# A change to a kernel

A Trainium2 kernel in Tile for eight cores. Each change is traced through the code before it is run; then its result is given, and at the end why.

## The inputs

From the reference program:

~~~python
D_MODEL = 1024
BATCH = 1
SEQ = 1024
DEPTH = 1
MEM_LEN = 256
C_CONV = D_MODEL
CONV_WIDTH = 31
SB_HEADS = 16
SB_HEAD_DIM = D_MODEL // SB_HEADS
D_ATT = SB_HEADS * SB_HEAD_DIM
N_BRANCHES = 2
D_IN = 2 * C_CONV + 3 * D_ATT + N_BRANCHES * D_MODEL
Q_BLOCK = 128
XA_HEADS = 4
XA_HEAD_DIM = D_MODEL // XA_HEADS
PEER_HEADS = 8
PEER_KEYS = 128
PEER_EXPERTS = PEER_KEYS * PEER_KEYS
PEER_QDIM = 256
PEER_HALF = PEER_QDIM // 2
PEER_TOPK = 16
TOK_BLOCK = 128
EPS = 1e-6
kernel_name = "hybrid_conv_stickbreak_peer_block"
_drawn_inputs = setup_float32
def setup_float32(seed: int = 0) -> dict:
    key = jax.random.key(0)
    ks = jax.random.split(key, 26)
    def nrm(k, shape, scale):
        return jax.random.normal(k, shape, jnp.float32) * scale
    def gain(k, shape):
        return 1.0 + 0.01 * jax.random.normal(k, shape, jnp.float32)
    L = DEPTH
    return {
        "x": nrm(ks[0], (BATCH, SEQ, D_MODEL), 1.0),
        "mem": nrm(ks[1], (BATCH, MEM_LEN, D_MODEL), 1.0),
        "norm_mix_g": gain(ks[2], (L, D_MODEL)),
        "w_in": nrm(ks[3], (L, D_MODEL, D_IN), D_MODEL ** -0.5),
        "b_gate": nrm(ks[4], (L, N_BRANCHES * D_MODEL), 0.1),
        "conv_dw_w": nrm(ks[5], (L, CONV_WIDTH, C_CONV), CONV_WIDTH ** -0.5),
        "conv_dw_b": nrm(ks[6], (L, C_CONV), 0.02),
        "conv_ln_g": gain(ks[7], (L, C_CONV)),
        "conv_ln_b": nrm(ks[8], (L, C_CONV), 0.02),
        "w_conv_out": nrm(ks[9], (L, C_CONV, D_MODEL), C_CONV ** -0.5),
        "w_attn_out": nrm(ks[10], (L, D_ATT, D_MODEL), D_ATT ** -0.5),
        "w_out": nrm(ks[11], (L, D_MODEL, D_MODEL), D_MODEL ** -0.5),
        "norm_xattn_g": gain(ks[12], (L, D_MODEL)),
        "norm_mem_g": gain(ks[13], (L, D_MODEL)),
        "w_xq": nrm(ks[14], (L, D_MODEL, D_MODEL), D_MODEL ** -0.5),
        "w_xkv": nrm(ks[15], (L, D_MODEL, 2 * D_MODEL), D_MODEL ** -0.5),
        "w_xo": nrm(ks[16], (L, D_MODEL, D_MODEL), D_MODEL ** -0.5),
        "norm_ffn_g": gain(ks[17], (L, D_MODEL)),
        "w_peer_q": nrm(ks[18], (L, D_MODEL, PEER_HEADS * PEER_QDIM), D_MODEL ** -0.5),
        "peer_sub_keys": nrm(ks[19], (L, 2, PEER_KEYS, PEER_HALF), PEER_HALF ** -0.5),
        "peer_u": nrm(ks[20], (L, PEER_EXPERTS, D_MODEL), D_MODEL ** -0.5),
        "peer_v": nrm(ks[21], (L, PEER_EXPERTS, D_MODEL), PEER_HEADS ** -0.5),
        "norm_final_g": gain(ks[22], (D_MODEL,)),
    }
def setup_float32(seed=0):
    import zlib
    import numpy as np
    out = dict(_drawn_inputs(seed))
    spreads = {}
    factors = {'norm_mix_g': 4.025,
     'conv_ln_g': 5.307,
     'conv_ln_b': 3.843,
     'norm_xattn_g': 8.0,
     'norm_mem_g': 8.0,
     'norm_ffn_g': 26.352,
     'norm_final_g': 31.792}
    for name, (base, spread) in spreads.items():
        noise = np.random.default_rng([zlib.crc32(name.encode()), seed]).standard_normal(out[name].shape)
        drawn = base * np.exp(spread * noise) if base else spread * noise
        out[name] = __import__('jax').numpy.asarray(drawn.astype(out[name].dtype))
    for name, factor in factors.items():
        out[name] = (out[name] * factor).astype(out[name].dtype)
    return out
def setup_inputs():
    return {k: jnp.asarray(v).astype(jnp.bfloat16) for k, v in setup_float32(0).items()}
~~~

## The kernel

This version passes the check below. Parts that the changes do not touch are left out, as marked.

~~~python
import random
import concourse.bass as bass
from concourse import mybir
from concourse.masks import make_identity
DT = mybir.dt
F32, BF, HF = DT.float32, DT.bfloat16, DT.float16
AL = mybir.AluOpType
AF = mybir.ActivationFunctionType
AX = mybir.AxisListType
RG = [list(range(8))]
CORES = ("core_a", "core_b", "hbm")
EPS = 1e-6
# ... lines 13 to 20 left out
NPE, NPO = 8, 6
LIFE = {
    "xn": (16384, 0, 0), "xh": (16384, 0, 2), "xl": (16384, 0, 2),
    "wq": (2048, 0, 1), "wk": (2048, 0, 1), "wv": (2048, 0, 1),
    "wa": (2048, 0, 1), "wg": (2048, 0, 1), "wc": (2048, 0, 2), "wt": (2048, 0, 2),
    "rbc": (4096, 0, 2), "diag": (NPE * 256, 0, 3),
    "memn": (4096, 0, 2), "wxk": (2048, 0, 2), "wxv": (2048, 0, 2),
    "mh": (4096, 2, 2), "ml": (4096, 2, 2), "kv32": (2048, 2, 2), "rmb": (1024, 2, 2),
    "kvs": (2048, 2, 4), "kvall": (16384, 4, 9),
    "t0": (4096, 1, 2), "t1": (4096, 1, 2), "t2": (4096, 1, 2),
    "qh": (2048, 1, 4), "ql": (2048, 1, 4), "kh": (2048, 1, 4), "kl": (2048, 1, 4),
    "vh": (2048, 1, 4), "vl": (2048, 1, 4),
    "b0": (4096, 2, 4), "b1": (4096, 2, 4), "c0": (4128, 2, 4), "c1": (4128, 2, 4),
    "w0": (2048, 2, 4), "w1": (2048, 2, 4), "w2": (2048, 2, 4), "w3": (2048, 2, 4),
# ... lines 35 to 58 stand in the diff
}
def _pack(order, limit):
    pos = {}
    for n in order:
        sz, s, e = LIFE[n]
        sz = (sz + 31) // 32 * 32
        busy = sorted((pos[m], pos[m] + (LIFE[m][0] + 31) // 32 * 32) for m in pos
# ... lines 66 to 85 left out
def kernel(tc, ins, outs):
    nc = tc.nc
    V, S, G, PE, SY = nc.vector, nc.scalar, nc.gpsimd, nc.tensor, nc.sync
    pid = nc.partition_id()
# ... lines 90 to 93 left out
    with tc.sbuf_pool(name="cst", bufs=1) as cp, tc.sbuf_pool(name="main", bufs=1) as mp, \
            tc.psum_pool(name="pb", bufs=3) as pb, tc.psum_pool(name="psm", bufs=2) as psm:
        def T(n, shape, dt):
            return mp.tile(shape, dt, name=n + "_t", tag=n, offset=pos[n])
        def big(dt=F32, w=1024):
            return pb.tile([128, w], dt, name="big", tag="big")
        def sm(dt=F32, w=512):
            return psm.tile([128, w], dt, name="sm", tag="sm")
# ... lines 102 to 107 left out
        def coll(*x):
            colls(x)
        A2A = "R p S f -> S p R f"
        AG = "R p f -> S p R f"
        def bc(ap, n):
            return ap.unsqueeze(1).to_broadcast([128, n, ap.shape[-1]])
        def bl_(ap, n):
            return ap.unsqueeze(2).to_broadcast([128, ap.shape[1], n])
        xn = T("xn", [128, 8, 1024], BF)
        vn0 = cp.tile([8, 128], BF, name="vn0")
        S.dma_start(out=vn0[:], in_=ins["norm_mix_g"][0].rearrange("(a b) -> a b", b=128))
# ... lines 119 to 132 left out
        wq = wslice("wq", 2048)
        wk = wslice("wk", 3072)
# ... lines 135 to 146 left out
        DWW, DWB, BG0, BG1, GMEM, GXA, GFFN, LNG, LNB, GFIN = 0, 31, 32, 33, 34, 42, 50, 58, 66, 74
        xo = T("xo", [128, 1024], BF)
        SY.dma_start(out=xo[:], in_=ins["x"][0, bass.ds(pid * 128, 128), :])
        memn = T("memn", [128, 2, 1024], BF)
        SY.dma_start(out=memn[:], in_=ins["mem"][0].rearrange("(a p) d -> p a d", p=128))
        wkv_ = ins["w_xkv"][0].rearrange("(k p) n -> p k n", p=128)
        wxk = T("wxk", [128, 8, 128], BF)
        SY.dma_start(out=wxk[:], in_=wkv_[:, :, bass.ds(pid * 128, 128)])
        wxv = T("wxv", [128, 8, 128], BF)
        SY.dma_start(out=wxv[:], in_=wkv_[:, :, bass.ds(pid * 128 + 1024, 128)])
        wc = wslice("wc", 5120)
        wt = wslice("wt", 6144)
        skn = cp.tile([128, 2, 128], BF, name="skn")
        SY.dma_start(out=skn[:], in_=ins["peer_sub_keys"][0].rearrange("a n c -> n a c"))
        def wfull(n, src):
            w = T(n, [128, 8, 1024], BF)
            SY.dma_start(out=w[:], in_=src.rearrange("(k p) n -> p k n", p=128))
            return w
        idf = cp.tile([128, 128], F32, name="idf")
        make_identity(nc, idf[:])
        idb = cp.tile([128, 128], BF, name="idb")
        V.tensor_copy(idb[:], idf[:])
        idh = cp.tile([128, 128], HF, name="idh")
        V.tensor_copy(idh[:], idf[:])
        onb = cp.tile([128, 128], BF, name="onb")
        V.memset(onb[:], 1.0 / 1024)
        zero = cp.tile([128, 1], F32, name="zero")
        V.memset(zero[:], 0.0)
        epsT = cp.tile([128, 1], F32, name="epsT")
        V.memset(epsT[:], EPS)
        msk = cp.tile([128, 128], BF, name="msk")
        V.memset(msk[:], 0.0)
        G.affine_select(out=msk[:], in_=msk[:], pattern=[[-1, 128]], compare_op=AL.is_gt, fill=-1e30, base=0, channel_multiplier=1)
        ioi = cp.tile([128, 128], DT.int32, name="ioi")
# ... lines 181 to 188 stand in the diff
        V.tensor_copy(gmx[:], pv[:, 0:8])
        xh = T("xh", [128, 8, 1024], HF)
        xl = T("xl", [128, 8, 1024], HF)
        for k in range(8):
            ps = sm(BF, 1024) if k % 2 else big(BF, 2048)
            for t in range(8):
                PE.transpose(ps[:, t * 128:(t + 1) * 128], xn[:, t, k * 128:(k + 1) * 128], idb[:])
            S.activation(xh[:, k, :], ps[:, 0:1024], AF.Copy, scale=gmx[:, k:k + 1])
            V.scalar_tensor_tensor(xl[:, k, :], ps[:, 0:1024], gmx[:, k:k + 1], xh[:, k, :], AL.mult, AL.subtract)
        ssq = cp.tile([128, 8], F32, name="ssq")
        junk = cp.tile([128, 1024], BF, name="junk")
        for t in range(8):
            S.activation(junk[:], xn[:, t, :], AF.Square, accum_out=ssq[:, t:t + 1])
        rst = cp.tile([128, 8], F32, name="rst")
        S.activation(rst[:], ssq[:], AF.Sqrt, scale=1.0 / 1024, bias=epsT[:])
        V.reciprocal(rst[:], rst[:])
        def gemm1(w, lo=True):
            ps = big()
            for hf in range(2):
                sl = slice(hf * 512, hf * 512 + 512)
                for k in range(8):
                    PE.matmul(ps[:, sl], w[:, k, :], xh[:, k, sl], start=(k == 0), stop=(k == 7 and not lo))
                    if lo:
                        PE.matmul(ps[:, sl], w[:, k, :], xl[:, k, sl], start=False, stop=(k == 7))
# ... lines 213 to 220 left out
        pv = sm(BF, 1024)
        PE.transpose(pv[:, 0:90], vn[:, :], idb[0:90, 0:90])
        vT = cp.tile([128, 90], F32, name="vT")
        V.tensor_copy(vT[:], pv[:, 0:90])
        rbc = T("rbc", [128, 1024], F32)
        for hf in range(2):
            pr = sm()
            for t in range(4):
                tt = hf * 4 + t
                PE.matmul(pr[:, t * 128:(t + 1) * 128], rst[:, tt:tt + 1].to_broadcast([128, 128]), idf[:], start=True, stop=True)
            S.activation(rbc[:, hf * 512:hf * 512 + 512], pr[:], AF.Copy)
# ... lines 232 to 245 stand in the diff
        S.activation(tg[:], tg[:], AF.Sigmoid)
        V.tensor_tensor(tg[:], tg[:], rbc[:], AL.mult)
        u = T("u", [128, 1056], HF)
        V.memset(u[:, 0:30], 0.0)
        u32 = T("u32", [128, 1056], F32)
# ... lines 251 to 258 stand in the diff
            for k in range(8):
                PE.matmul(pvv[:, sl], xh[:, k, sl], wv[:, k, :], start=(k == 0), stop=False)
                PE.matmul(pvv[:, sl], xl[:, k, sl], wv[:, k, :], start=False, stop=(k == 7))
        v32 = tmp()
        V.tensor_tensor(v32[:].rearrange("p (a b) -> p a b", b=128), pvv[:].rearrange("p (a b) -> p a b", b=128),
                        bl_(rst[:], 128), AL.mult)
        vh = T("vh", [128, 8, 128], HF)
        S.activation(vh[:].rearrange("p a b -> p (a b)"), v32[:], AF.Copy)
        vl = T("vl", [128, 8, 128], HF)
        G.tensor_tensor(vl[:].rearrange("p a b -> p (a b)"), v32[:], vh[:].rearrange("p a b -> p (a b)"), AL.subtract)
        Wc = wfull("Wc", ins["w_conv_out"][0])
        ps = sm(BF, 1024)
        for k in range(8):
            PE.transpose(ps[:, k * 128:(k + 1) * 128], xo[:, k * 128:(k + 1) * 128], idb[:])
        xT = T("xT", [128, 1024], BF)
        S.activation(xT[:], ps[:], AF.Copy)
        skT = cp.tile([128, 2, 128], BF, name="skT")
        ps = sm(BF, 1024)
        for a in range(2):
            PE.transpose(ps[:, a * 128:(a + 1) * 128], skn[:, a, :], idb[:])
        V.tensor_copy(skT[:].rearrange("p a b -> p (a b)"), ps[:, 0:256])
        kvs = T("kvs", [128, 1024], BF)
        def mem_a():
            mh = T("mh", [128, 8, 256], BF)
            ml = T("ml", [128, 8, 256], BF)
            for kk in range(2):
                ps = sm(BF, 1024)
                for k4 in range(4):
                    for a in range(2):
                        k = kk * 4 + k4
                        PE.transpose(ps[:, k4 * 256 + a * 128:k4 * 256 + a * 128 + 128], memn[:, a, k * 128:(k + 1) * 128], idb[:])
                for k4 in range(4):
# ... lines 291 to 301 left out
        def mem_b(mh, ml, rsm):
            prm = sm()
            for a in range(2):
                PE.matmul(prm[:, a * 128:(a + 1) * 128], rsm[:, a:a + 1].to_broadcast([128, 128]), idf[:], start=True, stop=True)
# ... lines 306 to 308 left out
            pk = sm()
            for k in range(8):
                PE.matmul(pk[:, 0:256], wxk[:, k, :], mh[:, k, :], start=(k == 0), stop=False)
                PE.matmul(pk[:, 0:256], wxk[:, k, :], ml[:, k, :], start=False, stop=(k == 7))
            V.tensor_tensor(kv32[:, 0, :], pk[:, 0:256], rmb[:], AL.mult)
            pk2 = sm()
            for a in range(2):
                for k in range(8):
                    PE.matmul(pk2[:, a * 128:(a + 1) * 128], mh[:, k, a * 128:(a + 1) * 128], wxv[:, k, :], start=(k == 0), stop=False)
                    PE.matmul(pk2[:, a * 128:(a + 1) * 128], ml[:, k, a * 128:(a + 1) * 128], wxv[:, k, :], start=False, stop=(k == 7))
            V.tensor_tensor(kv32[:, 1, :].rearrange("p (a b) -> p a b", b=128), pk2[:, 0:256].rearrange("p (a b) -> p a b", b=128),
                            bl_(rsm[:], 128), AL.mult)
            kvv = kvs[:].rearrange("p (a h n) -> p a h n", a=2, h=2)
            V.tensor_copy(kvv[:, :, 0, :], kv32[:])
            V.tensor_tensor(kvv[:, :, 1, :], kv32[:], kvv[:, :, 0, :], AL.subtract)
        snd1 = T("snd1", [128, 8, 3, 128], F32)
        def gate(gi, w, col):
            ps = gemm1(w, False)
            tg = tmp()
            V.tensor_tensor(tg[:], ps[:], rbc[:], AL.mult)
            S.activation(snd1[:, :, 1 + gi, :], tg[:].rearrange("p (a b) -> p a b", b=128), AF.Sigmoid, bias=vT[:, col:col + 1])
        ya = T("ya", [128, 1024], F32)
        yb = T("yb", [128, 1024], F32)
        yc = T("yc", [128, 1024], F32)
        def conv_v(j0, j1):
            for j in range(NPE + NPO + j0, min(31, NPE + NPO + j1)):
                wj = vT[:, DWW + j:DWW + j + 1]
                if j == NPE + NPO:
# ... lines 337 to 349 stand in the diff
                for j in range(NPE):
                    PE.matmul(ps[:, hf * 512:hf * 512 + 512], diag[:, j, :], u[:, j + hf * 512:j + hf * 512 + 512],
                              start=(j == 0), stop=(j == NPE - 1))
            return ps
        cts = []
        for n in range(2):
            c = T("c%d" % n, [128, 1032], F32)
            V.memset(c[:, 1024:1025], 1.0)
            cts.append(c)
        snd2 = T("snd2", [128, 8, 128], F32)
        HS = (slice(0, 64), slice(64, 128))
        def qk(i):
            n = 128 * (i + 1)
            qs = slice(i * 128, i * 128 + 128)
            zs = [big(), big()]
            for c0 in range(0, n, 512):
                c1 = min(n, c0 + 512)
                cs = slice(c0, c1)
                for m, (qq, kk) in enumerate(((qh, kh), (qh, kl), (ql, kh))):
                    for h in range(2):
                        PE.matmul(zs[h][:, cs], qq[HS[h], qs], kk[HS[h], cs], start=(m == 0), stop=(m == 2 and c1 < n))
            for h in range(2):
                PE.matmul(zs[h][:, n - 128:n], idb[:], msk[:], start=False, stop=True)
            return zs
        def chain(i, zs):
            n = 128 * (i + 1)
            ws = []
            for h in range(2):
                b = T("b%d" % h, [128, 1024], F32)
                S.activation(b[:, 0:n], zs[h][:, 0:n], AF.Sigmoid, scale=-0.125)
                c = cts[h]
# ... lines 381 to 387 stand in the diff
            n = 128 * (i + 1)
            wTs = []
            for h in range(2):
                pt = sm(HF, 1024)
                for j in range(i + 1):
                    PE.transpose(pt[:, j * 128:(j + 1) * 128], ws[h][:, j * 128:(j + 1) * 128], idh[:])
                wT = T("T%d" % h, [128, 1024], HF)
                S.activation(wT[:, 0:n], pt[:, 0:n], AF.Copy)
                wTs.append(wT)
            po = sm()
            for j in range(i + 1):
                for m, vv in enumerate((vh, vl)):
                    for h in range(2):
                        PE.matmul(po[HS[h], 0:128], vv[:, j, HS[h]], wTs[h][:, j * 128:(j + 1) * 128],
                                  start=(j == 0 and m == 0), stop=(j == i and m == 1))
            V.tensor_copy(snd2[:, i, :], po[:, 0:128])
        def un_load(e):
# ... lines 405 to 446 stand in the diff
        coll(rcv2[:], snd2[:], "rearrange", A2A)
        uT = T("uT", [128, 8, 2048], BF)
        def u_prep(e):
            un = uns[e]
            ps = sm(BF, 1024)
            for k in range(8):
                PE.transpose(ps[:, k * 128:(k + 1) * 128], un[:, k * 128:(k + 1) * 128], idb[:])
            o = uT[:, :, e * 128:(e + 1) * 128]
            i_ = ps[:].rearrange("p (a b) -> p a b", b=128)
            if e % 2:
                V.tensor_copy(o, i_)
            else:
# ... lines 459 to 483 stand in the diff
        yh = T("ah", [128, 8, 128], HF)
        V.tensor_copy(yh[:], y)
        ps = sm()
        colsum(yh[:], ps, slice(0, 128))
        colsum(ysq[:], ps, slice(128, 256))
        st = cp.tile([128, 3, 128], F32, name="st")
        V.tensor_copy(st[:, 0, :], ps[:, 0:128])
        V.tensor_tensor(st[:, 1, :], st[:, 0, :], st[:, 0, :], AL.mult)
# ... lines 492 to 590 stand in the diff
        ge = [T("ge%d" % h, [128, 16, 512], BF) for h in range(2)]
        def a_unit(n):
            h, e = n // 8, n % 8 * 2
            ps = big()
            for e2 in range(2):
                for k in range(8):
                    PE.matmul(ps[:, e2 * 512:e2 * 512 + 512], uT[:, k, (e + e2) * 128:(e + e2 + 1) * 128],
                              h3all[:, :, k, h * 64:h * 64 + 64], start=(k == 0), stop=(k == 7))
            S.activation(ge[h][:, e:e + 2, :].rearrange("p e t -> p (e t)"), ps[:], AF.Gelu_apprx_tanh)
        NA = 11
        for n in range(NA):
            a_unit(n)
        TV = cp.tile([128, 16, 16], F32, name="TV")
        TI = cp.tile([128, 16, 16], DT.uint32, name="TI")
        for g in range(16):
            V.max(TV[:, g, 0:8], sc[:, g, :])
            V.max_index(TI[:, g, 0:8], TV[:, g, 0:8], sc[:, g, :])
# ... lines 608 to 615 stand in the diff
        V.tensor_tensor(cand[:], TVv[:, :, 0, :].unsqueeze(3).to_broadcast([128, 8, 16, 16]),
                        TVv[:, :, 1, :].unsqueeze(2).to_broadcast([128, 8, 16, 16]), AL.add)
        BV = cp.tile([128, 8, 16], F32, name="BV")
        BI = cp.tile([128, 8, 16], DT.uint32, name="BI")
        for h in range(8):
            ch = cand[:, h].rearrange("p a b -> p (a b)")
            V.max(BV[:, h, 0:8], ch)
            V.max_index(BI[:, h, 0:8], BV[:, h, 0:8], ch)
            V.match_replace(ch, BV[:, h, 0:8], ch, -3e38)
            V.max(BV[:, h, 8:16], ch)
            V.max_index(BI[:, h, 8:16], BV[:, h, 8:16], ch)
        AR = cp.tile([128, 8, 16], DT.uint32, name="AR")
# ... lines 628 to 686 stand in the diff
                o = ge[h][:, e:e + 4, :].rearrange("p e (r t) -> p e r t", r=8)
                V.tensor_tensor(o, o, Gr[h][:, :, e:e + 4, :].rearrange("p r e t -> p e r t"), AL.mult)
        def v_part(h, q):
            snd = T("s%d%d" % (h, q), [128, 8, 4, 64], BF)
            for d2 in range(2):
                ps = big()
                for dd in range(2):
                    d = q * 4 + d2 * 2 + dd
                    for e in range(16):
                        PE.matmul(ps[:, dd * 512:dd * 512 + 512], Vw[:, e, d * 128:(d + 1) * 128], ge[h][:, e, :],
                                  start=(e == 0), stop=(e == 15))
                S.activation(snd[:, :, d2 * 2:d2 * 2 + 2, :].rearrange("p r d t -> p d r t"),
                             ps[:].rearrange("p (d r t) -> p d r t", d=2, r=8), AF.Copy)
            rc = T("r%d%d" % (h, q), [128, 8, 4, 64], BF)
            coll(rc[:].rearrange("p r d t -> p r (d t)"), snd[:].rearrange("p r d t -> p r (d t)"), "rearrange", A2A)
            return rc
        def finish(h, rcs):
            ps = sm()
            for q in range(2):
                for r in range(8):
                    PE.matmul(ps[:, q * 256:q * 256 + 256], idb[:], rcs[q][:, r, :, :].rearrange("p d t -> p (d t)"),
                              start=(r == 0), stop=(r == 7))
            x3 = T("x3%d" % h, [128, 8, 64], F32)
            V.tensor_tensor(x3[:], ps[:].rearrange("p (d t) -> p d t", t=64), x2[:, :, h * 64:h * 64 + 64], AL.add)
            sq = T("sq%d" % h, [128, 8, 64], BF)
            S.activation(sq[:], x3[:], AF.Square)
            xg_ = T("xg%d" % h, [128, 8, 64], F32)
            V.tensor_tensor(xg_[:], x3[:], bl_(vT[:, GFIN:GFIN + 8], 64), AL.mult)
            pf = sm()
            for d in range(8):
                PE.matmul(pf[0:64, 0:1], sq[:, d, :], onb[:, 0:1], start=(d == 0), stop=(d == 7))
# ... lines 718 to 720 left out
            pt = big()
# ... lines 722 to 737 left out
~~~

## The check

Each version is built for the chip and then run in the instruction-level simulator with its race detector on. The run must end, and the outputs must be finite and agree with the reference within bounds. A version can fail by a data race, a semaphore race, a deadlock, NaN or inf, wrong values, a read of memory that it has not written, or a refusal by the build. The simulator fills memory that was never written with NaN and refuses most reads of bytes that still belong to an earlier tile. Tile gives a tile its slot at its first write; tiles of one tag take their slots in the order in which the code first writes them, while other ready work may be reordered; a deadlock over slots is found when the kernel is built.

## Change 1, to the kernel above

~~~diff
--- before.py
+++ after.py
@@ -35,24 +35,25 @@
     "T0": (2048, 2, 4), "T1": (2048, 2, 4),
     "snd2": (4096, 2, 5), "u": (2112, 1, 3), "u32": (4224, 1, 3), "ya": (4096, 1, 3), "yb": (4096, 1, 3), "yc": (4096, 1, 3),
     "snd1": (12288, 2, 4), "rcv1": (12288, 4, 8), "rcv2": (4096, 5, 8),
-    "Wc": (16384, 1, 7), "Wa": (16384, 3, 8), "Wo": (16384, 3, 8),
-    "Wxq": (16384, 4, 9), "Wxo": (16384, 7, 10), "Wpq0": (16384, 8, 11), "Wpq1": (16384, 9, 11),
+    "Wc": (16384, 1, 7), "Wa": (16384, 2, 8), "Wo": (16384, 3, 8),
+    "Wxq": (16384, 4, 9), "Wxo": (16384, 7, 10),
     "xo": (2048, 0, 1), "xT": (2048, 1, 8),
     "un0": (2048, 4, 6), "un1": (2048, 4, 6), "un2": (2048, 4, 6), "un3": (2048, 4, 6),
     "uT": (32768, 5, 13),
     "k0": (4096, 5, 11), "k1": (4096, 5, 11), "k2": (4096, 5, 11), "k3": (4096, 5, 11),
-    "ah": (2048, 5, 10), "al": (2048, 5, 10), "bh": (2048, 7, 10), "bl": (2048, 7, 10),
+    "ah": (2048, 5, 11), "al": (2048, 5, 11), "bh": (2048, 7, 11), "bl": (2048, 7, 11),
     "x1": (4096, 8, 10), "p": (2048, 9, 10), "pT": (2048, 9, 10),
     "x2": (4096, 10, 16), "h3": (2048, 10, 11), "h3all": (16384, 10, 13),
-    "pq": (4096, 11, 12), "sc": (8192, 11, 12),
+    "wpo": (4096, 2, 3), "wpT": (4096, 3, 4), "Wps": (4096, 4, 9), "Wpa": (32768, 9, 11),
+    "sc": (8192, 11, 12),
     "Vw": (32768, 11, 15),
     "ge0": (16384, 12, 15), "ge1": (16384, 12, 15),
     "Gs0": (16384, 13, 14), "Gs1": (16384, 13, 14), "Gr0": (16384, 13, 15), "Gr1": (16384, 14, 15),
     "s00": (4096, 15, 16), "s01": (4096, 15, 16), "s10": (4096, 15, 16), "s11": (4096, 15, 16),
     "r00": (4096, 15, 16), "r01": (4096, 15, 16), "r10": (4096, 15, 16), "r11": (4096, 15, 16),
-    "cand": (8192, 12, 12), "eq1": (8192, 12, 12), "eq2": (8192, 12, 12),
-    "sel": (1536, 12, 13), "selT": (1536, 13, 13),
-    "oA0": (2048, 13, 13), "oA1": (2048, 13, 13), "oB0": (2048, 13, 13), "oB1": (2048, 13, 13),
+    "cand": (8192, 12, 12), "eq1": (4096, 12, 12), "eq2": (4096, 12, 12),
+    "sel": (768, 12, 13), "selT": (1536, 13, 13),
+    "oA0": (4096, 13, 13), "oA1": (4096, 13, 13), "oB0": (4096, 13, 13), "oB1": (4096, 13, 13),
     "x30": (2048, 15, 16), "x31": (2048, 15, 16), "xg0": (2048, 15, 16), "xg1": (2048, 15, 16),
     "sq0": (1024, 15, 16), "sq1": (1024, 15, 16),
     "os0": (2048, 15, 16), "os1": (2048, 15, 16), "oa0": (16384, 15, 16), "oa1": (16384, 15, 16),
@@ -181,8 +182,6 @@
         G.iota(ioi[:], [[1, 128]], base=0, channel_multiplier=0)
         ioh = cp.tile([128, 128], HF, name="ioh")
         V.tensor_copy(ioh[:], ioi[:])
-        io16 = cp.tile([128, 16], F32, name="io16")
-        V.tensor_copy(io16[:], ioi[:, 0:16])
         pv = sm(BF, 1024)
         PE.transpose(pv[:, 0:8], vn0[:, :], idb[0:8, 0:8])
         gmx = cp.tile([128, 8], F32, name="gmx")
@@ -232,14 +231,14 @@
         diag = T("diag", [128, NPE, 128], HF)
         for j in range(NPE):
             G.tensor_scalar(diag[:, j, :], idh[:], vT[:, DWW + j:DWW + j + 1], None, AL.mult)
-        def hilo(w, nh, nl):
+        def hilo(w, nh, nl, eng):
             ps = gemm1(w)
             q32 = tmp()
             V.tensor_tensor(q32[:], ps[:], rbc[:], AL.mult)
             h = T(nh, [128, 1024], BF)
             S.activation(h[:], q32[:], AF.Copy)
             l = T(nl, [128, 1024], BF)
-            G.tensor_tensor(l[:], q32[:], h[:], AL.subtract)
+            eng.tensor_tensor(l[:], q32[:], h[:], AL.subtract)
             return h, l
         tg = tmp()
         V.tensor_tensor(tg[:], psg[:], rbc[:], AL.mult)
@@ -251,8 +250,8 @@
         V.memset(u32[:, 0:30], 0.0)
         V.tensor_tensor(u32[:, 30:1054], psa[:], tg[:], AL.mult)
         S.activation(u[:, 30:1054], u32[:, 30:1054], AF.Copy)
-        qh, ql = hilo(wq, "qh", "ql")
-        kh, kl = hilo(wk, "kh", "kl")
+        qh, ql = hilo(wq, "qh", "ql", G)
+        kh, kl = hilo(wk, "kh", "kl", V)
         pvv = big()
         for t in range(8):
             sl = slice(t * 128, t * 128 + 128)
@@ -337,13 +336,33 @@
                     V.tensor_scalar(ya[:], u32[:, j:j + 1024], wj, vT[:, DWB:DWB + 1], AL.mult, AL.add)
                 else:
                     V.scalar_tensor_tensor(ya[:], u32[:, j:j + 1024], wj, ya[:], AL.mult, AL.add)
-        for j in range(NPE, NPE + NPO):
-            wj = vT[:, DWW + j:DWW + j + 1]
-            if j == NPE:
-                G.tensor_scalar(yb[:], u32[:, j:j + 1024], wj, None, AL.mult)
-            else:
-                G.tensor_scalar(yc[:], u32[:, j:j + 1024], wj, None, AL.mult)
-                G.tensor_tensor(yb[:], yb[:], yc[:], AL.add)
+        def conv_g(j0, j1):
+            for j in range(NPE + j0, min(NPE + NPO, NPE + j1)):
+                wj = vT[:, DWW + j:DWW + j + 1]
+                if j == NPE:
+                    G.tensor_scalar(yb[:], u32[:, j:j + 1024], wj, None, AL.mult)
+                else:
+                    G.tensor_scalar(yc[:], u32[:, j:j + 1024], wj, None, AL.mult)
+                    G.tensor_tensor(yb[:], yb[:], yc[:], AL.add)
+        wpo = T("wpo", [128, 8, 256], BF)
+        SY.dma_start(out=wpo[:], in_=ins["w_peer_q"][0].rearrange("(k p) n -> p k n", p=128)[:, :, bass.ds(pid * 256, 256)])
+        Wa = wfull("Wa", ins["w_attn_out"][0])
+        def wp_prep():
+            wpT = T("wpT", [128, 2, 1024], BF)
+            for g in range(2):
+                ps = sm(BF, 1024)
+                for k in range(8):
+                    PE.transpose(ps[:, k * 128:(k + 1) * 128], wpo[:, k, g * 128:(g + 1) * 128], idb[:])
+                S.activation(wpT[:, g, :], ps[:], AF.Copy)
+            Wps = T("Wps", [128, 8, 2, 128], HF)
+            for g in range(2):
+                for k4 in range(2):
+                    ps = sm()
+                    for k in range(4):
+                        PE.matmul(ps[:, k * 128:(k + 1) * 128], wpT[:, g, (k4 * 4 + k) * 128:(k4 * 4 + k + 1) * 128], skT[:, g, :],
+                                  start=True, stop=True)
+                    S.activation(Wps[:, k4 * 4:k4 * 4 + 4, g, :], ps[:].rearrange("p (a b) -> p a b", b=128), AF.Copy)
+            return Wps
         def conv_p():
             ps = big()
             for hf in range(2):
@@ -381,7 +400,7 @@
                 V.tensor_tensor_scan(c[:, 1024 - n:1024][:, ::-1], b[:, 0:n][:, ::-1],
                                      zero[:].to_broadcast([128, n]), 1.0, AL.mult, AL.add)
                 w = T("w%d" % (2 * (i % 2) + h), [128, 1024], HF)
-                V.tensor_tensor(w[:, 0:n], c[:, 1025 - n:1025], c[:, 1024 - n:1024], AL.subtract)
+                G.tensor_tensor(w[:, 0:n], c[:, 1025 - n:1025], c[:, 1024 - n:1024], AL.subtract)
                 ws.append(w)
             return ws
         def tp(i, ws):
@@ -405,42 +424,41 @@
             un = T("un%d" % (e % 4), [128, 1024], BF)
             SY.dma_start(out=un[:], in_=ins["peer_u"][0, e * 128:(e + 1) * 128, :])
             return un
-        mm = None
         prev = None
-        rcv1 = kvall = None
+        conv_g(0, 2)
         for i in reversed(range(8)):
             if i == 4:
-                Wa = wfull("Wa", ins["w_attn_out"][0])
                 Wo = wfull("Wo", ins["w_out"][0])
             ws = chain(i, qk(i))
             if i == 7:
                 mm = mem_a()
-                conv_v(0, 2)
+                conv_v(0, 3)
             if i == 6:
                 mem_b(*mm)
-                conv_v(2, 5)
+                conv_v(3, 7)
+                conv_g(2, 4)
             if i == 5:
                 gate(0, wc, BG0)
                 gate(1, wt, BG1)
-                conv_v(5, 8)
+                conv_v(7, 11)
+                conv_g(4, 6)
             if i == 4:
-                conv_v(8, 12)
-            if i == 3:
                 psc_ = conv_p()
-                conv_v(12, 17)
+                conv_v(11, 17)
             if prev is not None:
                 tp(i + 1, prev)
-            if i == 3:
+            if i == 4:
                 V.tensor_tensor(ya[:], ya[:], yb[:], AL.add)
                 V.tensor_tensor(snd1[:, :, 0, :], psc_[:].rearrange("p (a b) -> p a b", b=128),
                                 ya[:].rearrange("p (a b) -> p a b", b=128), AL.add)
-            if i == 2:
+            if i == 3:
+                Wps = wp_prep()
                 rcv1 = T("rcv1", [128, 8, 3, 128], F32)
                 kvall = T("kvall", [128, 8, 1024], BF)
                 colls((rcv1[:].rearrange("p r a f -> p r (a f)"), snd1[:].rearrange("p r a f -> p r (a f)"), "rearrange", A2A),
                       (kvall[:], kvs[:], "repeat", AG))
+                uns = [un_load(e) for e in range(4)]
                 Wxq = wfull("Wxq", ins["w_xq"][0])
-                uns = [un_load(e) for e in range(4)]
             prev = ws
         tp(0, prev)
         rcv2 = T("rcv2", [128, 8, 128], F32)
@@ -459,25 +477,34 @@
                 S.activation(o, i_, AF.Copy)
             if e + 4 < 16:
                 uns.append(un_load(e + 4))
-        def gemmT(W, acts):
+        HK = (slice(0, 4), slice(4, 8))
+        def gemmT(W, acts, mid=None):
             ps = big()
-            for d in range(8):
-                ds_ = slice(d * 128, d * 128 + 128)
-                m = [(k, a) for k in range(8) for a in acts]
-                for n_, (k, a) in enumerate(m):
-                    PE.matmul(ps[:, ds_], W[:, k, ds_], a[:, k, :], start=(n_ == 0), stop=(n_ == len(m) - 1))
+            for half in range(2):
+                for kc in range(2):
+                    for d in range(half * 4, half * 4 + 4):
+                        ds_ = slice(d * 128, d * 128 + 128)
+                        m = [(k, a) for k in range(kc * 4, kc * 4 + 4) for a in acts]
+                        for n_, (k, a) in enumerate(m):
+                            PE.matmul(ps[:, ds_], W[:, k, ds_], a[:, k, :], start=(kc == 0 and n_ == 0),
+                                      stop=(kc == 1 and n_ == len(m) - 1))
+                if half == 0 and mid is not None:
+                    mid()
             return ps
         def colsum(ap, ps, sl):
             for k in range(8):
                 PE.matmul(ps[:, sl], onb[:], ap[:, k, :], start=(k == 0), stop=(k == 7))
         def r3(ap):
             return ap.rearrange("p (a b) -> p a b", b=128)
-        def split(src, nh, nl, dt):
-            h = T(nh, [128, 8, 128], dt)
-            S.activation(h[:], src, AF.Copy)
-            l = T(nl, [128, 8, 128], dt)
-            V.tensor_tensor(l[:], src, h[:], AL.subtract)
-            return [h, l]
+        class Split:
+            def __init__(self, nh, nl, dt):
+                self.h = T(nh, [128, 8, 128], dt)
+                self.l = T(nl, [128, 8, 128], dt)
+            def put(self, src, k):
+                S.activation(self.h[:, k, :], src[:, k, :], AF.Copy)
+                V.tensor_tensor(self.l[:, k, :], src[:, k, :], self.h[:, k, :], AL.subtract)
+            def both(self):
+                return [self.h, self.l]
         y = rcv1[:, :, 0, :]
         ysq = T("k0", [128, 8, 128], BF)
         S.activation(ysq[:], y, AF.Square)
@@ -492,99 +519,122 @@
         V.tensor_tensor(st[:, 2, :], ps[:, 128:256], st[:, 1, :], AL.subtract)
         S.activation(st[:, 2, :], st[:, 2, :], AF.Sqrt, bias=epsT[:])
         V.reciprocal(st[:, 2, :], st[:, 2, :])
-        yc = T("k1", [128, 8, 128], F32)
-        V.tensor_tensor(yc[:], y, bc(st[:, 0, :], 8), AL.subtract)
-        V.tensor_tensor(yc[:], yc[:], bc(st[:, 2, :], 8), AL.mult)
+        ycn = T("k1", [128, 8, 128], F32)
+        V.tensor_tensor(ycn[:], y, bc(st[:, 0, :], 8), AL.subtract)
+        V.tensor_tensor(ycn[:], ycn[:], bc(st[:, 2, :], 8), AL.mult)
         sy = T("k2", [128, 8, 128], F32)
-        for k in range(8):
-            S.activation(sy[:, k, :], yc[:, k, :], AF.Silu, scale=vT[:, LNG + k:LNG + k + 1], bias=vT[:, LNB + k:LNB + k + 1])
-        sys_ = split(sy[:], "ah", "al", HF)
-        for e in range(16):
+        sp = Split("ah", "al", HF)
+        for c in HK:
+            for k in range(c.start, c.stop):
+                S.activation(sy[:, k, :], ycn[:, k, :], AF.Silu, scale=vT[:, LNG + k:LNG + k + 1], bias=vT[:, LNB + k:LNB + k + 1])
+            sp.put(sy, c)
+        pco = gemmT(Wc, sp.both())
+        gco = T("k3", [128, 8, 128], F32)
+        for c in HK:
+            V.tensor_tensor(gco[:, c, :], r3(pco[:])[:, c, :], rcv1[:, c, 1, :], AL.mult)
+        for e in range(8):
             u_prep(e)
-        pco = gemmT(Wc, sys_)
         Wxo = wfull("Wxo", ins["w_xo"][0])
-        gco = T("k3", [128, 8, 128], F32)
-        V.tensor_tensor(gco[:], r3(pco[:]), rcv1[:, :, 1, :], AL.mult)
-        Wpq = [wfull("Wpq0", ins["w_peer_q"][0][:, 0:1024])]
-        pao = gemmT(Wa, split(rcv2[:], "bh", "bl", HF))
+        sp = Split("bh", "bl", HF)
+        for c in HK:
+            sp.put(rcv2, c)
+        pao = gemmT(Wa, sp.both())
+        for e in range(8, 16):
+            u_prep(e)
         mix = T("k0", [128, 8, 128], F32)
-        V.tensor_tensor(mix[:], r3(pao[:]), rcv1[:, :, 2, :], AL.mult)
-        V.tensor_tensor(mix[:], mix[:], gco[:], AL.add)
+        sp = Split("ah", "al", HF)
+        for c in HK:
+            V.tensor_tensor(mix[:, c, :], r3(pao[:])[:, c, :], rcv1[:, c, 2, :], AL.mult)
+            V.tensor_tensor(mix[:, c, :], mix[:, c, :], gco[:, c, :], AL.add)
+            sp.put(mix, c)
         dump("mix", mix[:])
-        px = gemmT(Wo, split(mix[:], "ah", "al", HF))
+        px = gemmT(Wo, sp.both())
         x1 = T("x1", [128, 8, 128], F32)
-        V.tensor_tensor(x1[:], r3(px[:]), r3(xT[:]), AL.add)
+        xg = T("k1", [128, 8, 128], F32)
+        sq = T("k2", [128, 8, 128], BF)
+        sp = Split("bh", "bl", BF)
+        for c in HK:
+            V.tensor_tensor(x1[:, c, :], r3(px[:])[:, c, :], r3(xT[:])[:, c, :], AL.add)
+            V.tensor_tensor(xg[:, c, :], x1[:, c, :], bl_(vT[:, GXA:GXA + 8], 128)[:, c, :], AL.mult)
+            sp.put(xg, c)
+            S.activation(sq[:, c, :], x1[:, c, :], AF.Square)
         dump("x1", x1[:])
-        Wpq.append(wfull("Wpq1", ins["w_peer_q"][0][:, 1024:2048]))
-        def rmsT(x, n):
-            sq = T(n, [128, 8, 128], BF)
-            S.activation(sq[:], x, AF.Square)
+        Wpa = T("Wpa", [128, 8, 8, 256], HF)
+        coll(Wpa[:].rearrange("p r k n -> p r (k n)"), Wps[:].rearrange("p k g n -> p (k g n)"), "repeat", AG)
+        def rms_bc(sq):
             ps = sm()
             colsum(sq[:], ps, slice(0, 128))
             r = cp.tile([128, 128], F32, name="rms", tag="rms")
             S.activation(r[:], ps[:, 0:128], AF.Sqrt, bias=epsT[:])
             V.reciprocal(r[:], r[:])
             return r
-        xg = T("k1", [128, 8, 128], F32)
-        V.tensor_tensor(xg[:], x1[:], bl_(vT[:, GXA:GXA + 8], 128), AL.mult)
-        hl = split(xg[:], "bh", "bl", BF)
-        r1 = rmsT(x1[:], "k2")
-        pxq = gemmT(Wxq, hl)
+        r1 = []
+        pxq = gemmT(Wxq, sp.both(), mid=lambda: r1.append(rms_bc(sq)))
         xq = T("k3", [128, 8, 128], F32)
-        V.tensor_tensor(xq[:], r3(pxq[:]), bc(r1[:], 8), AL.mult)
-        xqh, xql = split(xq[:], "ah", "al", BF)
+        sp = Split("ah", "al", BF)
         psc = big()
-        for hh in range(4):
-            o = psc[:, hh * 256:(hh + 1) * 256]
-            for k2 in range(2):
-                k = hh * 2 + k2
-                PE.matmul(o, xqh[:, k, :], kvall[:, k, 0:256], start=(k2 == 0), stop=False)
-                PE.matmul(o, xql[:, k, :], kvall[:, k, 0:256], start=False, stop=False)
-                PE.matmul(o, xqh[:, k, :], kvall[:, k, 256:512], start=False, stop=(k2 == 1))
+        pxo = big()
         mx = cp.tile([128, 3, 4], F32, name="mx")
-        V.tensor_reduce(mx[:, 0, :], psc[:].rearrange("p (a b) -> p a b", b=256), AX.X, AL.max)
-        V.tensor_scalar(mx[:, 1, :], mx[:, 0, :], -1.0 / 16, None, AL.mult)
-        ex = T("k0", [128, 4, 256], F32)
-        for hh in range(4):
-            S.activation(ex[:, hh, :], psc[:, hh * 256:(hh + 1) * 256], AF.Exp, scale=1.0 / 16, bias=mx[:, 1, hh:hh + 1],
-                         accum_out=mx[:, 2, hh:hh + 1])
-        V.reciprocal(mx[:, 2, :], mx[:, 2, :])
-        p = T("p", [128, 4, 256], HF)
-        V.tensor_tensor(p[:], ex[:], bl_(mx[:, 2, :], 256), AL.mult)
-        ps = sm(HF, 1024)
-        for a in range(8):
-            PE.transpose(ps[:, a * 128:(a + 1) * 128], p[:, a // 2, (a % 2) * 128:(a % 2) * 128 + 128], idh[:])
+        ex = T("p", [128, 4, 256], HF)
         pT = T("pT", [128, 8, 128], HF)
-        V.tensor_copy(pT[:].rearrange("p a b -> p (a b)"), ps[:])
-        pxo = big()
-        for d in range(8):
-            o = pxo[:, d * 128:(d + 1) * 128]
-            for a in range(2):
-                PE.matmul(o, kvall[:, d, 512 + a * 128:640 + a * 128], pT[:, (d // 2) * 2 + a, :], start=(a == 0), stop=False)
-                PE.matmul(o, kvall[:, d, 768 + a * 128:896 + a * 128], pT[:, (d // 2) * 2 + a, :], start=False, stop=(a == 1))
         xoh = T("bh", [128, 8, 128], HF)
-        S.activation(xoh[:], r3(pxo[:]), AF.Copy)
+        for c in HK:
+            V.tensor_tensor(xq[:, c, :], r3(pxq[:])[:, c, :], bc(r1[0][:], 4), AL.mult)
+            sp.put(xq, c)
+            for hh in range(c.start // 2, c.stop // 2):
+                o = psc[:, hh * 256:(hh + 1) * 256]
+                for k2 in range(2):
+                    k = hh * 2 + k2
+                    PE.matmul(o, sp.h[:, k, :], kvall[:, k, 0:256], start=(k2 == 0), stop=False)
+                    PE.matmul(o, sp.l[:, k, :], kvall[:, k, 0:256], start=False, stop=False)
+                    PE.matmul(o, sp.h[:, k, :], kvall[:, k, 256:512], start=False, stop=(k2 == 1))
+                V.tensor_reduce(mx[:, 0, hh:hh + 1], o, AX.X, AL.max)
+                V.tensor_scalar(mx[:, 1, hh:hh + 1], mx[:, 0, hh:hh + 1], -1.0 / 16, None, AL.mult)
+                S.activation(ex[:, hh, :], o, AF.Exp, scale=1.0 / 16, bias=mx[:, 1, hh:hh + 1], accum_out=mx[:, 2, hh:hh + 1])
+                V.reciprocal(mx[:, 2, hh:hh + 1], mx[:, 2, hh:hh + 1])
+                dg = cp.tile([128, 128], HF, name="dg%d" % hh)
+                V.tensor_scalar(dg[:], idh[:], mx[:, 2, hh:hh + 1], None, AL.mult)
+                pt = sm()
+                for a in range(2):
+                    PE.matmul(pt[:, a * 128:(a + 1) * 128], ex[:, hh, a * 128:(a + 1) * 128], dg[:], start=True, stop=True)
+                V.tensor_copy(pT[:, hh * 2:hh * 2 + 2, :], r3(pt[:, 0:256]))
+                for d in (2 * hh, 2 * hh + 1):
+                    o = pxo[:, d * 128:(d + 1) * 128]
+                    for a in range(2):
+                        PE.matmul(o, kvall[:, d, 512 + a * 128:640 + a * 128], pT[:, hh * 2 + a, :], start=(a == 0), stop=False)
+                        PE.matmul(o, kvall[:, d, 768 + a * 128:896 + a * 128], pT[:, hh * 2 + a, :], start=False, stop=(a == 1))
+            S.activation(xoh[:, c, :], r3(pxo[:])[:, c, :], AF.Copy)
         px = gemmT(Wxo, [xoh])
         x2 = T("x2", [128, 8, 128], F32)
-        V.tensor_tensor(x2[:], r3(px[:]), x1[:], AL.add)
+        xg = T("k1", [128, 8, 128], F32)
+        sq = T("k2", [128, 8, 128], BF)
+        xgh = T("ah", [128, 8, 128], HF)
+        for c in HK:
+            V.tensor_tensor(x2[:, c, :], r3(px[:])[:, c, :], x1[:, c, :], AL.add)
+            S.activation(sq[:, c, :], x2[:, c, :], AF.Square)
+            V.tensor_tensor(xg[:, c, :], x2[:, c, :], bl_(vT[:, GFFN:GFFN + 8], 128)[:, c, :], AL.mult)
+            V.tensor_copy(xgh[:, c, :], xg[:, c, :])
         dump("x2", x2[:])
-        xg = T("k1", [128, 8, 128], F32)
-        V.tensor_tensor(xg[:], x2[:], bl_(vT[:, GFFN:GFFN + 8], 128), AL.mult)
-        r2 = rmsT(x2[:], "k2")
+        r2 = rms_bc(sq)
         h3 = T("h3", [128, 8, 128], HF)
         V.tensor_tensor(h3[:], xg[:], bc(r2[:], 8), AL.mult)
         h3all = T("h3all", [128, 8, 8, 128], HF)
         coll(h3all[:].rearrange("p r k t -> p r (k t)"), h3[:].rearrange("p k t -> p (k t)"), "repeat", AG)
-        pq = T("pq", [128, 16, 128], HF)
-        for a in range(2):
-            ps = gemmT(Wpq[a], [h3])
-            S.activation(pq[:, a * 8:(a + 1) * 8, :], r3(ps[:]), AF.Copy)
+        pr2 = sm()
+        for k in range(8):
+            PE.matmul(pr2[:, 0:1], sq[:, k, :], onb[:, 0:1], start=(k == 0), stop=(k == 7))
+        r2t = cp.tile([128, 1], F32, name="r2t")
+        S.activation(r2t[:], pr2[:, 0:1], AF.Sqrt, bias=epsT[:])
+        V.reciprocal(r2t[:], r2t[:])
         sc = T("sc", [128, 16, 128], F32)
         for a in range(2):
             ps = big()
-            for g in range(8):
-                PE.matmul(ps[:, g * 128:(g + 1) * 128], pq[:, a * 8 + g, :], skT[:, g % 2, :], start=True, stop=True)
-            S.activation(sc[:, a * 8:(a + 1) * 8, :], r3(ps[:]), AF.Copy)
+            for r in range(4):
+                for k in range(8):
+                    PE.matmul(ps[:, r * 256:(r + 1) * 256], xgh[:, k, :], Wpa[:, a * 4 + r, k, :], start=(k == 0), stop=(k == 7))
+                if r % 2:
+                    g0 = a * 8 + (r - 1) * 2
+                    S.activation(sc[:, g0:g0 + 4, :], r3(ps[:, (r - 1) * 256:(r + 1) * 256]), AF.Copy, scale=r2t[:])
         dump("sc", sc[:])
         Vw = T("Vw", [128, 16, 1024], BF)
         SY.dma_start(out=Vw[:], in_=ins["peer_v"][0].rearrange("(e p) d -> p e d", p=128))
@@ -608,8 +658,8 @@
             V.match_replace(sc[:, g, :], TV[:, g, 0:8], sc[:, g, :], -3e38)
             V.max(TV[:, g, 8:16], sc[:, g, :])
             V.max_index(TI[:, g, 8:16], TV[:, g, 8:16], sc[:, g, :])
-        TF = cp.tile([128, 16, 16], F32, name="TF")
-        G.tensor_copy(TF[:], TI[:])
+        TF = cp.tile([128, 16, 16], HF, name="TF")
+        V.tensor_copy(TF[:], TI[:])
         cand = T("cand", [128, 8, 16, 16], F32)
         TVv = TV[:].rearrange("p (h a) k -> p h a k", a=2)
         TFv = TF[:].rearrange("p (h a) k -> p h a k", a=2)
@@ -628,59 +678,73 @@
         BR = cp.tile([128, 8, 16], DT.uint32, name="BR")
         V.tensor_scalar(AR[:], BI[:], 4, None, AL.logical_shift_right)
         V.tensor_scalar(BR[:], BI[:], 15, None, AL.bitwise_and)
-        ARf = cp.tile([128, 8, 16], F32, name="ARf")
-        BRf = cp.tile([128, 8, 16], F32, name="BRf")
-        V.tensor_copy(ARf[:], AR[:])
-        V.tensor_copy(BRf[:], BR[:])
-        sel = T("sel", [128, 3, 128], F32)
+        sel = T("sel", [128, 3, 128], HF)
         shp = [128, 8, 16, 16]
-        for a, rk in enumerate((ARf, BRf)):
-            eng = V if a == 0 else G
-            eq = T("eq%d" % (a + 1), shp, F32)
-            V.tensor_tensor(eq[:], rk[:].unsqueeze(3).to_broadcast(shp),
-                              io16[:].unsqueeze(1).unsqueeze(1).to_broadcast(shp), AL.is_equal)
-            eng.tensor_tensor(eq[:], eq[:], TFv[:, :, a, :].unsqueeze(2).to_broadcast(shp), AL.mult)
-            V.tensor_reduce(sel[:, a, :], eq[:].rearrange("p h k a -> p (h k) a"), AX.X, AL.add)
-        gt = sel[:, 2, :].rearrange("p (h k) -> p h k", k=16)
-        V.tensor_tensor(gt, BV[:], BV[:, :, 0:1].to_broadcast([128, 8, 16]), AL.subtract)
-        S.activation(gt, gt, AF.Exp)
+        for a, rk in enumerate((AR, BR)):
+            rp = cp.tile([128, 128, 2], HF, name="rp%d" % a)
+            V.tensor_copy(rp[:], rk[:].rearrange("p h k -> p (h k)").unsqueeze(2).to_broadcast([128, 128, 2]))
+            eq = T("eq%d" % (a + 1), [128, 128, 16], HF)
+            b4 = [128, 128, 8, 2]
+            V.tensor_tensor(eq[:].rearrange("p n (a b) -> p n a b", b=2), rp[:].unsqueeze(2).to_broadcast(b4),
+                            ioh[:, 0:16].rearrange("p (a b) -> p a b", b=2).unsqueeze(1).to_broadcast(b4), AL.is_equal)
+            e4 = eq[:].rearrange("p (h k) a -> p h k a", h=8)
+            V.tensor_tensor(e4, e4, TFv[:, :, a, :].unsqueeze(2).to_broadcast(shp), AL.mult)
+            for wd in (8, 4, 2):
+                V.tensor_tensor(eq[:, :, 0:wd], eq[:, :, 0:wd], eq[:, :, wd:2 * wd], AL.add)
+            V.tensor_tensor(sel[:, a, :], eq[:, :, 0], eq[:, :, 1], AL.add)
+        gt = cp.tile([128, 8, 16], F32, name="gt")
+        V.tensor_tensor(gt[:], BV[:], BV[:, :, 0:1].to_broadcast([128, 8, 16]), AL.subtract)
+        S.activation(gt[:], gt[:], AF.Exp)
         gs = cp.tile([128, 8], F32, name="gs")
-        V.tensor_reduce(gs[:], gt, AX.X, AL.add)
+        V.tensor_reduce(gs[:], gt[:], AX.X, AL.add)
         V.reciprocal(gs[:], gs[:])
-        V.tensor_tensor(gt, gt, bl_(gs[:], 16), AL.mult)
+        V.tensor_tensor(sel[:, 2, :].rearrange("p (h k) -> p h k", k=16), gt[:], bl_(gs[:], 16), AL.mult)
         dump("sel", sel[:])
-        ps = sm()
+        ps = sm(HF, 1024)
         for a in range(3):
-            PE.transpose(ps[:, a * 128:(a + 1) * 128], sel[:, a, :], idf[:])
-        selT = T("selT", [128, 3, 128], F32)
-        V.tensor_copy(selT[:].rearrange("p a b -> p (a b)"), ps[:, 0:384])
+            PE.transpose(ps[:, a * 128:(a + 1) * 128], sel[:, a, :], idh[:])
+        selT = T("selT", [128, 384, 2], HF)
+        V.tensor_copy(selT[:], ps[:, 0:384].unsqueeze(2).to_broadcast([128, 384, 2]))
         Gs = [T("Gs%d" % h, [128, 128, 64], HF) for h in range(2)]
         Gr = []
+        NT = 16
+        b4 = [128, NT, 64, 2]
+        iob = ioh[:].rearrange("p (a b) -> p a b", b=2).unsqueeze(1).to_broadcast(b4)
         def g_unit(n):
-            t0 = n * 8
-            oA = T("oA%d" % (n % 2), [128, 8, 128], HF)
-            oB = T("oB%d" % (n % 2), [128, 8, 128], HF)
-            for j in range(8):
-                t = t0 + j
-                V.tensor_scalar(oA[:, j, :], ioh[:], selT[:, 0, t:t + 1], None, AL.is_equal)
-                V.tensor_scalar(oB[:, j, :], ioh[:], selT[:, 1, t:t + 1], selT[:, 2, t:t + 1], AL.is_equal, AL.mult)
-            ps = big()
-            for j in range(8):
-                PE.matmul(ps[:, j * 128:(j + 1) * 128], oB[:, j, :], oA[:, j, :], start=True, stop=True)
-            o = Gs[n // 8][:, :, t0 % 64:t0 % 64 + 8].rearrange("p i t -> p t i")
-            S.activation(o, r3(ps[:]), AF.Copy)
+            t0 = n * NT
+            oA = T("oA%d" % (n % 2), [128, NT, 64, 2], HF)
+            oB = T("oB%d" % (n % 2), [128, NT, 64, 2], HF)
+            def row(a):
+                return selT[:, a * 128 + t0:a * 128 + t0 + NT, :].unsqueeze(2).to_broadcast(b4)
+            V.tensor_tensor(oB[:], iob, row(1), AL.is_equal)
+            if n < 4 and n % 2 == 0:
+                G.tensor_tensor(oB[:, 0:8], oB[:, 0:8], row(2)[:, 0:8], AL.mult)
+                V.tensor_tensor(oB[:, 8:16], oB[:, 8:16], row(2)[:, 8:16], AL.mult)
+            else:
+                V.tensor_tensor(oB[:], oB[:], row(2), AL.mult)
+            V.tensor_tensor(oA[:], iob, row(0), AL.is_equal)
+            for j0 in range(0, NT, 8):
+                ps = big()
+                for j in range(8):
+                    PE.matmul(ps[:, j * 128:(j + 1) * 128], oB[:, j0 + j, :, :].rearrange("p a b -> p (a b)"),
+                              oA[:, j0 + j, :, :].rearrange("p a b -> p (a b)"), start=True, stop=True)
+                o = Gs[t0 // 64][:, :, (t0 + j0) % 64:(t0 + j0) % 64 + 8].rearrange("p i t -> p t i")
+                S.activation(o, r3(ps[:]), AF.Copy)
         def g_coll(h):
             g = T("Gr%d" % h, [128, 8, 16, 64], HF)
             coll(g[:].rearrange("p r i t -> p r (i t)"), Gs[h][:].rearrange("p (s i) t -> p s (i t)", s=8), "rearrange", A2A)
             Gr.append(g)
         n = NA
-        for g in range(8):
+        for g in range(4):
+            g_unit(g)
             if n < 16:
                 a_unit(n)
                 n += 1
-            g_unit(g)
         g_coll(0)
-        for g in range(8, 16):
+        while n < 16:
+            a_unit(n)
+            n += 1
+        for g in range(4, 8):
             g_unit(g)
         def weigh(h):
             for e in range(0, 16, 4):
~~~

### Trace

1. The diff, hunk by hunk.
 - LIFE: `Wa` starts at 2. `Wpq0/1` and `pq` go. `wpo`, `wpT`, `Wps`, `Wpa` arrive. `eq*`, `sel`, `oA*/oB*` change size.
 - `io16` goes.
 - `hilo` takes an engine argument.
 - `conv_g`, `wpo`, an earlier `Wa` load and `wp_prep` arrive.
 - The `w` subtract moves from V to G.
 - The attention loop reschedules its convolution pieces.
 - `gemmT` gets a half/kc/d nest and a `mid` callback. `Split` replaces `split`.
 - The tail works in two halves. `Wpa` is gathered by a collective, and the cross attention uses `dg`.
 - Routing: `TF`, `sel` and `selT` become fp16, and `g_unit` takes 16 tokens.

2. Sizes.
 - `Wpa` [8,8,256] fp16 is 32768 bytes, `Wps` and `wpT` are 4096, `wpo` is 8*256*2 = 4096, and `eq` is 128*16*2 = 4096.
 - `sel` is 768, `selT` is 384*2*2 = 1536, and `oA` is 16*128*2 = 4096. All match LIFE.
 - The fullest stage looks like 2: xh+xl 32768, wc+wt 4096, rbc 4096, diag 2048, memn 4096, wxk+wxv 4096, mh+ml 8192, kv32 2048, rmb 1024, kvs 2048, t0-2 12288, qh..vl 12288.
 - It also has b 8192, c 8256, w 8192, T 4096, snd2 4096, u 2112, u32 4224, ya-yc 12288, snd1 12288, Wc 16384, Wa 16384, xT 2048, wpo 4096. The total is 191744.
 - The printed `cst` tiles add about 15.7 KB. About 5.5 KB remains of 208 KiB. The limit and the packing order are in lines left out, so no refusal follows.

3. Lifetimes in code order.
 - `wpo` is read in `wp_prep` at i=3, as is `wpT`. `Wps` is written there and is read by the collective after `x1`.
 - `Wa` and `Wo` are last read by `pao` and `px`, before `Wpa` is filled. `rcv1` and `xT` end before it as well.
 - `kvall` ends in the cross attention, before `x2`. `diag` is read by `conv_p` at i=4, before `wp_prep`.
 - No tile is revived after a later stage has taken its bytes.

4. Do `conv_g` and the `yc` name still meet? The closure reads `yc` of the kernel. The normalised tensor is now `ycn`, so the name is not rebound. With NPO=6, calls (0,2), (2,4), (4,6) cover j=8..13 once, and j=8 initialises `yb`. `conv_v` covers 0..3..7..11..17 without a gap, and 14+17 = 31. `ya+yb` follows at i=4. This closes.

5. Engine legality. `G.tensor_tensor(w...)` reads `c` and writes `w`, all SBUF. `eng.tensor_tensor(l...)` reads `q32` and `h`, all SBUF. In `g_unit` the G multiply reads `oB` and `selT`, both SBUF. No G instruction touches PSUM. `TF` holds indices up to 127, which are exact in fp16.

6. `wp_prep`. Output block (k,g) is a [d, key] matrix: `wpT` block transposed times `skT[:, g, :]`, contracting the 128 query dimensions. Each block is one matmul with start and stop. The four blocks share a bank, but a later start clears only bits, and nothing further accumulates into the earlier blocks. The data stays. This closes.

7. `gemmT` writes a `big` tile, [128,1024] fp32, which is two banks. For half=0, d=0..3 covers columns 0..511, exactly 2 KiB, so one bank. The order is now `for kc in range(2):` outside `for d in range(half * 4, half * 4 + 4):`, with `start=(kc == 0 and n_ == 0)`. Can four groups be open in one bank at once? By hand, with two entries in `acts`, so 8 matmuls per (kc,d):
 - kc=0, d=0: n_=0 has start and clears the bank's bits. Then n_=1..7 accumulate k=0..3 into columns 0..127 and those bits are set.
 - kc=0, d=1: n_=0 has start. It clears the bits of the whole bank on all quadrants, those of columns 0..127 included. The data of d=0 stays, with bits clear.
 - kc=0, d=2 and d=3: the same. After d=3 only columns 384..511 have bits set.
 - kc=1, d=0: n_=0 has start=False. The bits of columns 0..127 are clear, so this matmul overwrites the k=0..3 sum. Then n_=1..7 add the rest of k=4..7.
 - kc=1, d=1 and d=2: the same loss.
 - kc=1, d=3: bits set, so it adds correctly.
 - half=1 repeats this in the second bank with d=4..7: d=4, 5, 6 lose k=0..3, and d=7 is right.

8. Does the Trainium skill's PSUM page support this? Under its rule on `has_written`, a first matmul clears bits over the whole 2 KiB bank for the quadrants written. It says that a second group's start makes the first group's next unflagged matmul overwrite, with no error raised. All outputs here have M=128, so all four quadrants are touched. The removed code ran all k for one d before the next d, so its groups were never open together. TensorE matmuls start and complete in program order, so the overwrite does not depend on timing.

9. How far does it reach? `pco` (Wc), `pao` (Wa), `px` (Wo), `pxq` (Wxq) and `px` (Wxo) all go through `gemmT`. In each, 6 of 8 output blocks hold a sum over 512 of the 1024 inputs. `mix`, `x1`, the cross attention scores, `x2`, the expert scores `sc` and the output all inherit that. The values stay finite, since the remaining sums are ordinary numbers.

10. The other accumulations.
 - `psc`: heads 0 and 1 share a bank, but head 0's six matmuls end before head 1's start.
 - `pxo`: each d finishes its four matmuls before the next d.
 - `sc`: each r runs all eight k before the next r.
 - `pt` uses single matmuls. `pr2` and the `colsum` of `rms_bc` use tiles of their own; the two `colsum` calls before `st` share a tile, but the first ends before the second starts.
 These close.

11. PSUM slots. `pxq`, `psc` and `pxo` are three `big` tiles live together, and bufs is 3. They are first written in that order, and `pxq` is read in both trips without another `big` being needed. The `sm` tiles in between (`rms_bc`, `pt`) release after their copies. At i=4 `zs` takes two `big` slots, then `conv_p` takes one. No cycle appears.

12. First reads. `r1` is filled by `mid` after half=0, and `r1[0]` is read after `gemmT` returns. `sq` is written in both halves before. `xgh` is written in full before the `sc` matmuls. The transposes of fp16 `sel` use `idh` into an fp16 `sm` tile. The tree for wd=8, 4, 2 plus the final add sums 16 entries. No unwritten read shows.

13. Weighing. By the PSUM page the overwrite in `gemmT` does not depend on the schedule, and it hits five projections. The tight stage-2 space sum is only a possibility, with deciding lines left out. The forecast is a run that ends with finite outputs that disagree with the reference, because partial sums over k=0..3 are discarded for three blocks in every four.

Verdict before the run: it gives wrong values (chance of passing: 3 in 100).

### Result

The version deadlocked.

~~~text
concourse.bass_interp.DeadlockException: Deadlock detected!
Tile un0_t_1748 (needed by I-1749, InstDMACopy from kernel.py::425) is waiting for a slot of tag 'un0' of pool 'main' (bufs=1); live tiles on the bytes of that tag's free slots: Wxo_t_1601.
Tile un1_t_1760 (needed by I-1761, InstDMACopy from kernel.py::425) is waiting for a slot of tag 'un1' of pool 'main' (bufs=1); live tiles on the bytes of that tag's free slots: Wxo_t_1601.
Tile un2_t_1772 (needed by I-1773, InstDMACopy from kernel.py::425) is waiting for a slot of tag 'un2' of pool 'main' (bufs=1); live tiles on the bytes of that tag's free slots: Wxo_t_1601.
Tile un3_t_1784 (needed by I-1785, InstDMACopy from kernel.py::425) is waiting for a slot of tag 'un3' of pool 'main' (bufs=1); live tiles on the bytes of that tag's free slots: Wxo_t_1601.
If tiles on the same bytes must be live at the same time, give one of them other bytes, for example with offset= or a larger ring window.
Core 0, ins I-1787, InstMatmult from kernel.py::471 deadlocked waiting for instruction I-1749, InstDMACopy from kernel.py::425 to complete in instruction I-1787
Core 0, ins I-1788, InstMatmult from kernel.py::471 deadlocked waiting for instruction I-1749, InstDMACopy from kernel.py::425 to complete in instruction I-1788
Core 0, ins I-1788, InstMatmult from kernel.py::471 deadlocked waiting for instruction I-1787, InstMatmult from kernel.py::471 to start in instruction I-1788
Core 0, ins I-1789, InstMatmult from kernel.py::471 deadlocked waiting for instruction I-1787, InstMatmult from kernel.py::471 to start in instruction I-1789
Core 0, ins I-1790, InstMatmult from kernel.py::471 deadlocked waiting for instruction I-1788, InstMatmult from /opt
~~~

## Trying a fix

The message has tiles `un0_t_1748` to `un3_t_1784` waiting for bytes held by `Wxo_t_1601`. Their loads are those of experts 12 to 15, appended by `u_prep(8)` to `u_prep(11)`. The change split the `u_prep` loop and left `Wxo = wfull(...)` before its second half, although LIFE ends `un*` at 6 and starts `Wxo` at 7. `Wxo` is thus written first and is released only after its own `gemmT`. That product depends on `uT`-independent work queued behind the transposes: I-1787, the first of `u_prep(12)`, waits for load I-1749. The list of waits is cut. The repair here writes `Wxo` after all `un` loads; moving its line leaves the packing unchanged. Step 7's separate fault also needs mending: `kc` outside `d` opens four groups in one bank. Placing `kc` inside `d` closes each group first.

~~~diff
--- before.py
+++ after.py
@@ -482,6 +482,6 @@
             ps = big()
             for half in range(2):
-                for kc in range(2):
-                    for d in range(half * 4, half * 4 + 4):
+                for d in range(half * 4, half * 4 + 4):
+                    for kc in range(2):
                         ds_ = slice(d * 128, d * 128 + 128)
                         m = [(k, a) for k in range(kc * 4, kc * 4 + 4) for a in acts]
@@ -535,5 +535,4 @@
         for e in range(8):
             u_prep(e)
-        Wxo = wfull("Wxo", ins["w_xo"][0])
         sp = Split("bh", "bl", HF)
         for c in HK:
@@ -542,4 +541,5 @@
         for e in range(8, 16):
             u_prep(e)
+        Wxo = wfull("Wxo", ins["w_xo"][0])
         mix = T("k0", [128, 8, 128], F32)
         sp = Split("ah", "al", HF)
~~~

All `un` tiles are now first written before `Wxo`, whose load waits only for transposes that do not need it. The two halves of `u_prep`, `Split` and `mid` stay. Each `gemmT` group runs its sixteen or eight matmuls before the next start, so no open sum loses its bits. No bytes are added. The remaining risk is another slot cycle or race that the build's stop hid, since the packing lines are left out. Chance of passing: 77 in 100.

The patched version passed the check.

The run confirms that the two edits together pass; the patched version was not run on a chip, and neither edit was tested alone. The patch cures the deadlock. It gives up the `Wxo` load's start before `u_prep(8)` and the interleaving of four blocks in `gemmT`. The `un*` ends in `LIFE` are another place to mend. The patched order still first writes `bh` and `bl`, which start at stage 7, before `un_load(12)`, so the end at stage 6 stays untrue. The last use of those tiles before that load is in `pao`, which needs no `un` tile, so common bytes would not close a cycle there. The loads named "experts 12 to 15" are blocks 12 to 15 of 128 rows of `peer_u` each. "waits only for transposes" is unproven: `Wxo` has 16384 bytes, `un*` 8192, and the packing is left out.

## Why change 1 failed

Tiles placed by offset on common bytes get them in the order of their first writes, each after the last use of the earlier one; this is how Tile works. The tries leave vague how the product comes to wait for the transposes. Its operand `xoh` needs `r1`, which `rms_bc` computes through an `sm` tile. Tiles of one tag are first written in code order, so that tile stands behind the `sm` tile of `u_prep(12)`, whose transposes need the waiting load. Before the change, all sixteen `u_prep` calls preceded the `Wxo` load, so the end at stage 6 was true.

On a chip. The build stops while the instructions are being ordered, so no program exists and nothing reaches a chip.

The trace in hindsight. Step 3 went wrong: "No tile is revived after a later stage has taken its bytes." It checked `Wa`, `Wo`, `kvall`, `diag` and others, but not `un0` to `un3`, whose table lines the diff leaves alone. Step 1 reduced the split of the `u_prep` loop to "works in two halves", and no later step walked e=8, where `un_load(12)` follows the `Wxo` load.

Step 11's "No cycle appears" is false too: it let the `sm` tile of `rms_bc` release after its copy, but did not see that its first write stands behind that of `u_prep(12)`, which closes the cycle through `Wxo`.

Step 13's ranking is therefore wrong: a deadlock at build time comes before any value.

Steps 7 and 8 hold by the PSUM page of the Trainium skill. That fault never ran, because the build stopped first. The patched version does not have it: with `for kc in range(2):` inside the loop over `d`, each group ends before the next start in its bank.

To carry over. When a change moves a load or splits a loop in a kernel with hand-written lifetime stages, recheck the declared interval of every tile that the moved code still writes, including tiles whose table lines the diff leaves alone, against tiles first written in between.
